# A change to a kernel

A Trainium2 kernel in raw Bass. Each change is traced through the code before it is run; then its result is given, and at the end why.

## The inputs

From the reference program:

~~~python
D_MODEL = 1024
BATCH = 1
SEQ = 256
DEPTH = 2
N_EVEN = (DEPTH + 1) // 2
N_ODD = DEPTH // 2
EPS = 1e-6
GRID_W = 64
MEM_LEN = 256
MEM_HEADS = 4
MEM_HEAD_DIM = 64
MEM_WIDTH = MEM_HEADS * MEM_HEAD_DIM
NA_HEADS = 12
NA_HEAD_DIM = 64
NA_WIDTH = NA_HEADS * NA_HEAD_DIM
NA_WIN_ROWS = 8
NA_WIN_COLS = 16
NA_QBLOCK = 16
NA_BAND = 32
GLA_HEADS = 4
GLA_DK = 96
GLA_DV = 192
GLA_KW = GLA_HEADS * GLA_DK
GLA_VW = GLA_HEADS * GLA_DV
GLA_GATE_RANK = 16
GLA_GATE_NORM = 16.0
GLA_CHUNK = 64
D_FF = 2816
N_EXPERTS = 8
TOP_K = 2
D_FF_EXPERT = 3584
MOE_BLOCK = 256
MIX_WIDTH = NA_WIDTH + MEM_WIDTH
EVEN_IN = 3 * NA_WIDTH + MEM_WIDTH
ODD_IN = 2 * GLA_KW + 2 * GLA_VW + 2 * GLA_GATE_RANK + MEM_WIDTH
kernel_name = "hybrid_natten_gla_moe_encoder"
_drawn_inputs = setup_inputs
def setup_inputs(seed: int = 0) -> dict:
    key = jax.random.key(seed)
    ks = iter(jax.random.split(key, 32))
    D = D_MODEL
    def nrm(shape, scale):
        return scale * jax.random.normal(next(ks), shape, jnp.float32)
    def gain(shape):
        return 1.0 + nrm(shape, 0.02)
    return {
        "x": nrm((BATCH, SEQ, D), 1.0),
        "mem": nrm((BATCH, MEM_LEN, D), 1.0),
        "even_norm1": gain((N_EVEN, D)),
        "even_w_in": nrm((N_EVEN, D, EVEN_IN), D ** -0.5),
        "even_rpb": nrm((N_EVEN, NA_HEADS, 2 * NA_WIN_ROWS - 1, 2 * NA_WIN_COLS - 1), 0.2),
        "even_w_out": nrm((N_EVEN, MIX_WIDTH, D), MIX_WIDTH ** -0.5),
        "even_norm2": gain((N_EVEN, D)),
        "even_w_gate": nrm((N_EVEN, D, D_FF), D ** -0.5),
        "even_w_up": nrm((N_EVEN, D, D_FF), D ** -0.5),
        "even_w_down": nrm((N_EVEN, D_FF, D), D_FF ** -0.5),
        "odd_norm1": gain((N_ODD, D)),
        "odd_w_in": nrm((N_ODD, D, ODD_IN), D ** -0.5),
        "odd_w_gk_fwd": nrm((N_ODD, GLA_GATE_RANK, GLA_KW), GLA_GATE_RANK ** -0.5),
        "odd_b_gk_fwd": nrm((N_ODD, GLA_KW), 0.1),
        "odd_w_gk_bwd": nrm((N_ODD, GLA_GATE_RANK, GLA_KW), GLA_GATE_RANK ** -0.5),
        "odd_b_gk_bwd": nrm((N_ODD, GLA_KW), 0.1),
        "odd_g_norm": gain((N_ODD, GLA_DV)),
        "odd_w_out": nrm((N_ODD, MIX_WIDTH, D), MIX_WIDTH ** -0.5),
        "odd_norm2": gain((N_ODD, D)),
        "odd_w_router": nrm((N_ODD, D, N_EXPERTS), D ** -0.5),
        "odd_w_gate": nrm((N_ODD, N_EXPERTS, D, D_FF_EXPERT), D ** -0.5),
        "odd_w_up": nrm((N_ODD, N_EXPERTS, D, D_FF_EXPERT), D ** -0.5),
        "odd_w_down": nrm((N_ODD, N_EXPERTS, D_FF_EXPERT, D), D_FF_EXPERT ** -0.5),
        "mem_norm": gain((D,)),
        "w_mem_kv": nrm((D, 2 * MEM_WIDTH), D ** -0.5),
        "final_norm": gain((D,)),
    }
def setup_inputs(seed=0):
    import zlib
    import numpy as np
    out = dict(_drawn_inputs(seed))
    spreads = {}
    factors = {'even_norm1': 2.964,
     'odd_b_gk_fwd': 17.678,
     'mem_norm': 8.0,
     'final_norm': 21.973,
     'even_norm2': 5.982,
     'odd_w_gk_fwd': 7.024,
     'odd_w_gk_bwd': 8.0,
     'odd_b_gk_bwd': 8.0,
     'odd_g_norm': 59.508,
     'odd_norm2': 8.0,
     'odd_norm1': 2.762}
    for name, (base, spread) in spreads.items():
        noise = np.random.default_rng([zlib.crc32(name.encode()), seed]).standard_normal(out[name].shape)
        drawn = base * np.exp(spread * noise) if base else spread * noise
        out[name] = __import__('jax').numpy.asarray(drawn.astype(out[name].dtype))
    for name, factor in factors.items():
        out[name] = (out[name] * factor).astype(out[name].dtype)
    return out
~~~

## The kernel

This version passes the check below. Parts that the changes do not touch are left out, as marked.

~~~python
from contextlib import ExitStack
import concourse.bass as bass
from concourse import mybir
ALU = mybir.AluOpType
ACT = mybir.ActivationFunctionType
F32 = mybir.dt.float32
F32R = mybir.dt.float32r
I32 = mybir.dt.int32
AX_X = mybir.AxisListType.X
P = 128
D = 1024
T = 256
TT = T // P
KD = D // P
EPS = 1e-6
HEAD = 64
# ... lines 17 to 23 left out
GH, DK, DV = 4, 96, 192
KW, VW = GH * DK, GH * DV
CH = 64
NCH = T // CH
RANK = 16
# ... lines 29 to 33 left out
CUT = 3
# ... lines 35 to 37 left out
FC = 512
# ... lines 39 to 50 left out
S_OUT0 = S_IN0 + N_IN0
S_FF = S_OUT0 + N_OUT
# ... lines 53 to 59 stand in the diff
def moe_pieces(j):
    found = []
# ... lines 62 to 80 left out
def mix_tile(item):
    return item // 2 if item < 16 else 6 + (item - 16) // 2
# ... lines 83 to 85 left out
    same = (i // CH) == (j // CH)
# ... lines 87 to 115 left out
def build(nc, col, tables, shifts, x, mem, gains, rpb, gate_aug, g_norm, router, mem_kv, even_in, even_out,
          even_gate, even_up, even_down, odd_in, odd_out, exp_gate, exp_up, exp_down, out):
    with ExitStack() as ctx:
        def sb(name, shape, dt=F32):
            return ctx.enter_context(nc.sbuf_tensor(name, shape, dt))
        def sem(name):
            return ctx.enter_context(nc.semaphore(name))
        ps = ctx.enter_context(nc.psum_tensor("ps", [P, 8, 512], F32))
# ... lines 124 to 128 left out
        xt_hi = sb("xt_hi", [P, KD, T], F32R)
        xt_lo = sb("xt_lo", [P, KD, T], F32R)
        hT_hi = sb("hT_hi", [P, 2, 512], F32R)
        hT_lo = sb("hT_lo", [P, 2, 512], F32R)
        gain = sb("gain", [P, D])
        cst = sb("cst", [P, max(a + n for a, n in col.values())])
        mkT = sb("mkT", [P, 2, T])
        mv = sb("mv", [P, 2, 256])
# ... lines 137 to 140 left out
        gnb = sb("gnb", [P, DV])
# ... lines 142 to 150 left out
        def take(n):
            a = top[0]
            top[0] += n
            assert top[0] <= ARENA, top[0]
            return arena[:, a:a + n]
# ... lines 156 to 158 left out
        ident, iota = const("ident"), const("iota")
# ... lines 160 to 170 left out
        qg = take(GH * T).rearrange("p (h t) -> p h t", h=GH)
        kg = take(GH * T).rearrange("p (h t) -> p h t", h=GH)
# ... lines 173 to 179 stand in the diff
        qe_at = top[0]
        qe = take(2 * GH * T).rearrange("p (d x) -> p d x", d=2)
# ... lines 182 to 184 left out
        decay = take(2 * GH * NCH).rearrange("p (d n) -> p d n", d=2)
        gss = take(3 * 2 * GH).rearrange("p (x n) -> p x n", x=3)
        junk = arena[:, qe_at - 2 * DV:qe_at].rearrange("p (b n) -> p b n", b=2)
# ... lines 188 to 199 stand in the diff
        silu_sb = take(2 * 512).rearrange("p (b n) -> p b n", b=2)
        hid = take(2 * 512).rearrange("p (b n) -> p b n", b=2)
        pick = take(TT * P).rearrange("p (t s) -> p t s", t=TT)
# ... lines 203 to 208 left out
        def moe_raw(j):
# ... lines 210 to 213 left out
            for where, i, halves in moe_pieces(j):
                pieces.append((at, flat[where][:, HALF * i:HALF * (i + halves)]))
                at += HALF * halves
            return pieces
# ... lines 218 to 224 stand in the diff
            return ps[:, 4 + (first_bank + 2 * c + t) % 4, :]
        top[0] = r_at
# ... lines 227 to 236 left out
        def STATE_PS(d, k):
            bank, place = ((0, 0), (1, 0), (0, 1))[k] if d == 0 else ((1, 1), (2, 0), (5, 0))[k]
# ... lines 239 to 241 left out
        hi_ready, lo_ready, slot_done = sem("hi_ready"), sem("lo_ready"), sem("slot_done")
        tables_in, rpb_in, mem_in, x_in, gain_in = (
            sem("tables_in"), sem("rpb_in"), sem("mem_in"), sem("x_in"), sem("gain_in"))
        gnorm_in, router_in, gate_w_in, stored = (
            sem("gnorm_in"), sem("router_in"), sem("gate_w_in"), sem("stored"))
        half_ready, zT_ones, at_zeroed = sem("half_ready"), sem("zT_ones"), sem("at_zeroed")
        sumsq_ready, eps_added, rstd_ready, xn_ready = (
            sem("sumsq_ready"), sem("eps_added"), sem("rstd_ready"), sem("xn_ready"))
        turned, xt_hi_ready, xt_lo_ready = sem("turned"), sem("xt_hi_ready"), sem("xt_lo_ready")
        kv_copied_a, kv_copied_v = sem("kv_copied_a"), sem("kv_copied_v")
        rp_zeroed, rp_parts, bias_mm, bias_ready = sem("rp_zeroed"), sem("rp_parts"), sem("bias_mm"), sem("bias_ready")
        in0_copied_a, in0_copied_v = sem("in0_copied_a"), sem("in0_copied_v")
        scores_done, scores_max, probs_exp, probs_ready, probs_turned, probsT_ready, heads_done = (
            sem("scores_done"), sem("scores_max"), sem("probs_exp"), sem("probs_ready"),
            sem("probs_turned"), sem("probsT_ready"), sem("heads_done"))
        mix_hi, mix_lo, out_bank, out_added = sem("mix_hi"), sem("mix_lo"), sem("out_bank"), sem("out_added")
# ... lines 258 to 265 stand in the diff
            sem("exps_done"), sem("diff_ready"), sem("qk_ready"))
        kd_exp, kd_ready, kd_turned, kdt_ready = (
            sem("kd_exp"), sem("kd_ready"), sem("kd_turned"), sem("kdt_ready"))
        state_done, states_ready, at_done, at_ready, o_done, o_squared, o_ms, o_rstd, o_ready = (
            sem("state_done"), sem("states_ready"), sem("at_done"), sem("at_ready"), sem("o_done"),
            sem("o_squared"), sem("o_ms"), sem("o_rstd"), sem("o_ready"))
        sgn_ready, o_turned = sem("sgn_ready"), sem("o_turned")
        rt_cut = sem("rt_cut")
# ... lines 274 to 287 left out
        def _(sp):
# ... lines 289 to 322 left out
            for c in range(FF_N + 1):
                if c < FF_N:
                    put(ff_slot("gate", c), g3[:, :, FF_W * c:FF_W * (c + 1)])
                    put(ff_slot("up", c), u3[:, :, FF_W * c:FF_W * (c + 1)])
                if c >= 1:
# ... lines 328 to 338 stand in the diff
            def expert_loads(base, e, count=UNIT_SLOTS, first_unit=False):
# ... lines 340 to 342 left out
                for c in range(NC):
                    for half in range(2):
                        cols = slice(FC * c, FC * (c + 1))
# ... lines 346 to 377 left out
        def _(act):
            cut = [0]
            def high_to(last):
                while cut[0] <= last:
                    n = cut[0]
                    w = slot_width(n)
                    if n < S_MOE:
                        act.wait_ge(landed[n % RAW], 16 * (n // RAW + 1))
                    else:
                        act.wait_ge(moe_land[n - S_MOE], 16)
                    if n >= CUT:
                        act.wait_ge(slot_done, n - CUT + 1)
                    act.activation(w_hi[:, n % CUT, 0:w], raw[:, n % RAW, 0:w], ACT.Copy).then_inc(hi_ready, 1)
                    cut[0] += 1
            def products(n):
                high_to(n + CUT)
                act.wait_ge(slot_done, n + 1)
            def mean_squares(i, src, pieces):
                for t, n in pieces:
                    cols = slice(512 * n, 512 * (n + 1))
# ... lines 398 to 405 left out
            def attention(first, n, s, pT, steps):
                for step in steps:
                    if step < n:
                        i = first + step
                        act.wait_ge(scores_max, i + 1)
                        for t in range(2):
                            act.activation(s[:, i % 3, t, :], s[:, i % 3, t, :], ACT.Exp,
                                           bias=stat[:, i, t, 0:1],
                                           accum_out=stat[:, i, t, 1:2]).then_inc(probs_exp, 1)
                    if 2 <= step < n + 2:
                        i = first + step - 2
# ... lines 417 to 428 stand in the diff
            high_to(0)
# ... lines 430 to 433 left out
            act.wait_ge(slot_done, 2)
            for b in range(2):
                act.activation(mkT[:, b, :], ps[:, 4 + b, 0:T], ACT.Copy).then_inc(kv_copied_a, 1)
# ... lines 437 to 463 left out
            for c in range(FF_N):
# ... lines 465 to 470 left out
                if c >= 2:
                    act.wait_ge(slot_done, ff_slot("down", c - 2) + 1)
                act.activation(hT_hi[:, c % 2, :], hid[:, c % 2, :], ACT.Copy).then_inc(ff_hi, 1)
            high_to(S_IN1 - 2 + CUT)
            for q, piece in enumerate(BY_TOKEN):
# ... lines 476 to 502 stand in the diff
            for i in range(4):
# ... lines 504 to 530 stand in the diff
                               ps[:, b, :].rearrange("p (k t) -> p k t", k=2), ACT.Copy).then_inc(mix_hi, 1)
            for i in range(GH):
                if i == GH - 1:
# ... lines 534 to 605 left out
        def _(pool):
# ... lines 607 to 609 left out
            def inverse_root(i, pieces):
                for t in range(TT):
# ... lines 612 to 616 left out
                    pool.tensor_tensor(rstd[:, k:k + 1], ss[:, k, 0:1], mhalf[:, 0:1], ALU.pow
                                       ).then_inc(rstd_ready, 1)
# ... lines 619 to 627 stand in the diff
                pool.wait_ge(o_squared, TT * (i + 1))
                k = slice(TT * i, TT * (i + 1))
                pool.tensor_scalar(gss[:, 1, k], gss[:, 0, k], 1.0 / DV, EPS, ALU.mult, ALU.add).then_inc(o_ms, 1)
# ... lines 631 to 635 left out
        def _(dve):
# ... lines 637 to 643 left out
            def low_to(last):
                while cut[0] <= last:
                    n = cut[0]
                    w = slot_width(n)
                    dve.wait_ge(hi_ready, n + 1)
                    dve.tensor_tensor(w_lo[:, n % CUT, 0:w], raw[:, n % RAW, 0:w],
                                      w_hi[:, n % CUT, 0:w].bitcast(F32), ALU.subtract).then_inc(lo_ready, 1)
                    cut[0] += 1
            def products(n):
                low_to(n + CUT)
                dve.wait_ge(slot_done, n + 1)
# ... lines 655 to 669 left out
            def attention(first, n, s, pairs0, steps):
                for step in steps:
                    if step < n:
                        i = first + step
                        dve.wait_ge(scores_done, i + 1)
                        if step >= 3:
                            dve.wait_ge(probs_turned, i - 2)
                        for t in range(2):
                            src = ps[:, score_bank(i), T * t:T * (t + 1)]
                            if i < NA_HEADS:
                                x0 = i * NDR + 2 - 2 * t
                                mark(dve.scalar_tensor_tensor(
                                    s[:, i % 3, t, :], src, float(HEAD) ** -0.5,
                                    bias[:, x0:x0 + ROWS, :].rearrange("p x c -> p (x c)"), ALU.mult, ALU.add))
                            else:
                                mark(dve.tensor_scalar(s[:, i % 3, t, :], src, float(HEAD) ** -0.5, None, ALU.mult))
                        settle()
                        dve.tensor_reduce(stat[:, i, :, 0], s[:, i % 3], AX_X, ALU.max,
                                          negate=True).then_inc(scores_max, 1)
                    if 1 <= step <= n:
                        i = first + step - 1
                        dve.wait_ge(probs_exp, 2 * i + 2)
                        mark(dve.reciprocal(stat[:, i, :, 2], stat[:, i, :, 1]))
                        settle()
                        for t in range(2):
                            dve.tensor_scalar(s[:, i % 3, t, :], s[:, i % 3, t, :], stat[:, i, t, 2:3], None,
                                              ALU.mult).then_inc(probs_ready, 1)
# ... lines 697 to 704 stand in the diff
                    for t in range(TT):
                        if t == 0:
                            dve.wait_ge(out_bank, banks + c + 1)
                        else:
                            dve.wait_ge(slot_done, slot0 + 2 * c + 2)
                        hs = h[:, t, 512 * c:512 * (c + 1)]
                        dve.tensor_tensor(hs, hs, out_ps(first_bank, c, t), ALU.add).then_inc(out_added, 1)
# ... lines 712 to 776 left out
            for q, (t, n) in enumerate(BY_TOKEN):
                if q < 3:
                    dve.wait_ge(ff_bank, q + 1)
                else:
                    dve.wait_ge(slot_done, S_IN1)
                hs = h[:, t, 512 * n:512 * (n + 1)]
# ... lines 783 to 833 stand in the diff
                for t in range(TT):
                    dve.scalar_tensor_tensor(o1[:, t, c], o_ps(i, t), gss[:, 2, TT * i + t:TT * i + t + 1],
                                             sg[:, t, c], ALU.mult, ALU.mult).then_inc(o_ready, 1)
# ... lines 837 to 840 left out
            for i in range(GH):
# ... lines 842 to 859 left out
                for half in range(2):
                    r = slice(CH * half, CH * (half + 1))
# ... lines 862 to 877 stand in the diff
                    dve.wait_ge(sgn_ready, 1)
# ... lines 879 to 972 left out
            with dve.Fori(0, n_more + E) as u:
# ... lines 974 to 1007 left out
                for n in range(2):
                    k = slice(4 * n, 4 * n + 4)
                    dve.wait_ge(y_hi_ready, u * 2 + (n + 1))
                    dve.tensor_tensor(y_lo[:, k, :], ps[:, 5 + n, :].rearrange("p (k t) -> p k t", k=4),
                                      y_hi[:, k, :].bitcast(F32), ALU.subtract).then_inc(y_lo_ready, 1)
                for q, (t, n) in enumerate(BY_HALF):
                    hs = h[:, t, 512 * n:512 * (n + 1)]
                    dve.wait_ge(scattered, u * 4 + (q + 1))
                    dve.scalar_tensor_tensor(hs, ps[:, q, :], u_wt[:, t, bass.ds(u, 1)], hs, ALU.mult, ALU.add
                                             ).then_inc(h_added, 1)
                low_unit(UNIT_SLOTS - 2 + CUT)
# ... lines 1019 to 1028 stand in the diff
            def part(pair, *idx):
                return [a[(slice(None),) + idx] for a in pair]
            xt = (xt_hi, xt_lo)
            hT = (hT_hi, hT_lo)
            def turn(i):
                for t in range(TT):
                    for k in range(KD):
                        if k % 4 == 0:
                            pe.wait_ge(xn_ready, 4 * i + 2 * t + k // 4 + 1)
                        o = T * (k % 2) + P * t
# ... lines 1039 to 1045 stand in the diff
                    pe.wait_ge(lo_ready, n + 1)
                    if fresh is not None:
                        pe.wait_ge(*fresh[half])
                    for g, (dst, form, tok, cols) in enumerate(groups):
                        if before_last is not None and half == 0 and g == len(groups) - 1:
                            before_last()
# ... lines 1052 to 1061 stand in the diff
            all_t = slice(0, T)
            tok = [slice(P * t, P * (t + 1)) for t in range(TT)]
            def norm_halves(i):
                return [(xt_lo_ready, 4 * i + 2), (xt_lo_ready, 4 * i + 4)]
            def attention(first, n, pT, q_of, k_of, v_of, pairs0, steps):
                ahead = 1 if first == 0 else 0
                for step in steps:
                    if step < n:
                        i = first + step
                        r = slice(HEAD * (i % 2), HEAD * (i % 2) + HEAD)
                        banks = 4 if first == 0 else 2
                        if step >= banks:
                            pe.wait_ge(scores_max, i - banks + 1)
                        for t in range(TT):
                            ins = pe.matmul(ps[:, score_bank(i), T * t:T * (t + 1)], q_of(i)[r, tok[t]], k_of(i)[r, :],
                                            start=True, stop=True)
                        ins.then_inc(scores_done, 1)
# ... lines 1079 to 1103 stand in the diff
                for g in range(g0, g1):
                    if g >= 2:
# ... lines 1106 to 1146 left out
            attention(*attention0, range(0, 2))
            project(S_IN0 + 8, gs, halves=range(1, 2))
# ... lines 1149 to 1159 stand in the diff
                if c < FF_N:
                    for kind in ("gate", "up"):
# ... lines 1162 to 1174 left out
                if c >= 1:
# ... lines 1176 to 1180 left out
                    for t in range(TT):
                        for half in range(2):
# ... lines 1183 to 1186 left out
                                           i == 0 and j == 0, i == FF_N - 1 and j == 1)
                            if i == FF_N - 1 and (t, half) != BY_TOKEN[-1]:
# ... lines 1189 to 1234 stand in the diff
                    for t in range(TT):
# ... lines 1236 to 1248 stand in the diff
                        n = k if d == 0 else 3 - k
                        r = slice(CH * (n % 2), CH * (n % 2) + CH)
# ... lines 1251 to 1253 left out
            def chunk_products(i):
                for t in range(TT):
                    for d in range(2):
# ... lines 1257 to 1263 stand in the diff
                pe.wait_ge(o_ready, TT * (b + 2))
                for k in (2 * b, 2 * b + 1):
                    for t in range(TT):
# ... lines 1267 to 1279 stand in the diff
                    state_products(i + 1)
                pe.wait_ge(states_ready, 2 * (i + 1))
# ... lines 1282 to 1286 left out
                for t in range(TT):
                    c0 = DV * t
                    pe.matmul(ps[:, 6 + i % 2, c0:c0 + DV], at[:, i % 2, t, :], v1[:, t, DV * i:DV * (i + 1)],
                              start=True, stop=False, skip_group_check=True)
                    for d in range(2):
                        for half in range(2):
# ... lines 1293 to 1295 left out
                            if 0 <= k <= 2:
                                ins = pe.matmul(ps[CH * half:CH * half + CH, 6 + i % 2, c0:c0 + DV],
                                                qe[0:DK, d, o:o + CH], state_bufs[i % 2][0:DK, d, k, :],
# ... lines 1299 to 1305 stand in the diff
            for k in range(KD):
                if k % 2 == 0:
# ... lines 1308 to 1432 left out
~~~

## The check

Each version is built for the chip and then run in the instruction-level simulator with its race detector on. The run must end, and the outputs must be finite and agree with the reference within bounds. A version can fail by a data race, a semaphore race, a deadlock, NaN or inf, wrong values, a read of memory that it has not written, or a refusal by the build. The simulator fills memory that was never written with NaN and refuses most reads of bytes that still belong to an earlier tile.

## Change 1, to the kernel above

~~~diff
--- before.py
+++ after.py
@@ -53,7 +53,9 @@
 S_IN1 = S_FF + N_FF
 S_OUT1 = S_IN1 + N_IN1
 S_MOE = S_OUT1 + N_OUT
-IN1_COLS = [(0, KW), (KW, KW)] + [(2 * KW + 384 * i, 384) for i in range(4)] + [(2 * KW + 2 * VW, 2 * RANK + 256)]
+IN1_COLS = ([(2 * KW + 2 * VW, 2 * RANK + 256), (0, KW), (KW, KW)]
+            + [(2 * KW + VW + 384 * i, 384) for i in range(2)] + [(2 * KW + 384 * i, 384) for i in range(2)])
+I_Z, I_Q, I_K, I_G, I_V = S_IN1, S_IN1 + 2, S_IN1 + 4, S_IN1 + 6, S_IN1 + 10
 BY_TOKEN = [(t, n) for t in range(TT) for n in range(2)]
 BY_HALF = [(t, n) for n in range(2) for t in range(TT)]
 BIAS_A, BIAS_B, BIAS_GROUPS = 4, 6, -(-GRID_W // 7)
@@ -173,7 +175,6 @@
         v1 = take(TT * VW).rearrange("p (t n) -> p t n", t=TT)
         sg = take(TT * VW).rearrange("p (t n) -> p t n", t=TT)
         qm1 = take(2 * T).rearrange("p (i t) -> p i t", i=2)
-        z_sb = take(TT * 32).rearrange("p (t n) -> p t n", t=TT)
         glog = take(2 * TT * KW).rearrange("p (d t n) -> p d t n", d=2, t=TT)
         kdt = glog
         bt = take(2 * GH * T).rearrange("p (d x) -> p d x", d=2)
@@ -188,12 +189,12 @@
         state_bufs = [states, arena[:, qe_at - 2 * GH * T:qe_at - 2 * GH * T + 6 * DV].rearrange(
             "p (d k n) -> p d k n", d=2, k=3)]
         top[0] = qe_at
-        s_b = take(3 * 2 * T).rearrange("p (b t m) -> p b t m", b=3, t=2)
         pT_b = states[:].rearrange("p d k n -> p (d k n)")[:, 0:4 * T].rearrange("p (b j q) -> p b j q", b=2, j=2)
         top[0] = ke_at
         gk_w = take(2 * KW)
-        zT = take(2 * T).rearrange("p (d t) -> p d t", d=2)
+        zT = take(T)
         xn_flat = xn[:].rearrange("p t d -> p (t d)")
+        s_b = xn_flat[:, 0:3 * 2 * T].rearrange("p (b t m) -> p b t m", b=3, t=2)
         o1 = xn_flat[:, 0:TT * VW].rearrange("p (t n) -> p t n", t=TT)
         at = xn_flat[:, TT * VW:TT * VW + 2 * TT * P].rearrange("p (b t s) -> p b t s", b=2, t=TT)
         top[0] = 0
@@ -218,7 +219,14 @@
         def cum_ps(d):
             return ps[0:DK, 6 - 2 * d:8 - 2 * d, :].rearrange("p b (n c) -> p (b n) c", c=CH)
         def score_bank(i):
-            return (0, 1, 6, 7)[i % 4] if i < 16 else i % 2
+            return (0, 1, 6, 7)[i % 4] if i < 16 else 4 + i % 2
+        def probs_bank(i):
+            return 2 + i % 2 if i < 16 else 6
+        def pair_bank(i):
+            return 4 + i // 2 % 2 if i < 16 else 3
+        def mix_dst(pair, i):
+            mem1 = (i - 16) // 2
+            return pair[0][:, mix_tile(i), :] if i < 16 else pair[1][:, 0, T * mem1:T * (mem1 + 1)]
         def o_ps(i, t):
             return ps[:, 6 + i % 2, DV * t:DV * (t + 1)]
         def out_ps(first_bank, c, t):
@@ -258,8 +266,8 @@
         ff_silu, ff_hid, ff_hi, ff_lo, ff_bank, ff_added = (
             sem("ff_silu"), sem("ff_hid"), sem("ff_hi"), sem("ff_lo"), sem("ff_bank"), sem("ff_added"))
         in1_copied_a, in1_copied_v = sem("in1_copied_a"), sem("in1_copied_v")
-        zT_done, zT_ready, gate_done, gate_abs, gate_exp, gate_ln, gate_ready = (
-            sem("zT_done"), sem("zT_ready"), sem("gate_done"), sem("gate_abs"), sem("gate_exp"),
+        gk_zeroed, zT_ready, gate_done, gate_abs, gate_exp, gate_ln, gate_ready = (
+            sem("gk_zeroed"), sem("zT_ready"), sem("gate_done"), sem("gate_abs"), sem("gate_exp"),
             sem("gate_ln"), sem("gate_ready"))
         cum_done, blast_ready, decay_ready, exps_done, diff_ready, qk_ready = (
             sem("cum_done"), sem("blast_ready"), sem("decay_ready"),
@@ -328,11 +336,14 @@
                     put(ff_slot("down", c - 1), d3[:, 2 * (c - 1):2 * c, :])
                 if c == 3:
                     next_gain(3)
+                    sp.wait_ge(gk_zeroed, 1)
+                    for d in range(2):
+                        cols = slice(KW * d, KW * (d + 1))
+                        sp.dma_start(gk_w[RANK * d:RANK * (d + 1), cols], gate_aug[0:RANK, cols]).then_inc(gate_w_in, 16)
+                    sp.dma_start(gk_w[2 * RANK:2 * RANK + 1, :], gate_aug[RANK:RANK + 1, :]).then_inc(gate_w_in, 16)
             for i, (c0, width) in enumerate(IN1_COLS):
                 halves(S_IN1 + 2 * i, odd_in, c0, width)
                 if i == 2:
-                    sp.wait_ge(ff_added, 4)
-                    sp.dma_start(gk_w[0:RANK + 1, :], gate_aug).then_inc(gate_w_in, 16)
                     next_gain(4)
             for c in range(2):
                 halves(S_OUT1 + 2 * c, odd_out, 512 * c, 512)
@@ -417,12 +428,12 @@
                         act.wait_ge(probs_turned, i + 1)
                         if step >= 4:
                             act.wait_ge(heads_done, i - 1)
-                        act.activation(pT[:, i % 2].rearrange("p j q -> p (j q)"), ps[:, 2 + i % 2, :],
+                        act.activation(pT[:, i % 2].rearrange("p j q -> p (j q)"), ps[:, probs_bank(i), :],
                                        ACT.Copy).then_inc(probsT_ready, 1)
                     if step >= 4 and step % 2 == 0:
                         i = first + step - 3
                         act.wait_ge(heads_done, i + 1)
-                        act.activation(xt_hi[:, mix_tile(i), :], ps[:, 4 + i // 2 % 2, 0:T],
+                        act.activation(mix_dst((xt_hi, hT_hi), i), ps[:, pair_bank(i), 0:T],
                                        ACT.Copy).then_inc(mix_hi, 1)
             act.wait_ge(mem_in, 16)
             mean_squares(0, mem_sb, BY_TOKEN)
@@ -476,27 +487,12 @@
                 act.wait_ge(ff_added, q + 1)
                 mean_squares(3, h, [piece])
             turned_high(3)
-            products(S_IN1 + 1)
-            for i in (0, 2):
-                act.activation(qg[0:DK, i, :], ps[0:DK, 4 + i, 0:T], ACT.Copy,
-                               scale=float(DK) ** -0.5).then_inc(in1_copied_a, 1)
-            products(S_IN1 + 3)
-            for i in (0, 2):
-                act.activation(kg[0:DK, i, :], ps[0:DK, i, 0:T], ACT.Copy).then_inc(in1_copied_a, 1)
-            for c in range(2):
-                products(S_IN1 + 4 + 2 * c + 1)
-                act.activation(v1[:, 0, 384 * c:384 * (c + 1)], ps[:, 4 + 2 * c, 0:384],
-                               ACT.Copy).then_inc(in1_copied_a, 1)
-            for c in range(2):
-                products(S_IN1 + 8 + 2 * c + 1)
-                for t in range(TT):
-                    act.activation(sg[:, t, 384 * c:384 * (c + 1)], ps[:, 2 * c + t, 0:384],
-                                   ACT.Silu).then_inc(in1_copied_a, 1)
-            products(S_IN1 + 12)
-            act.wait_ge(slot_done, S_IN1 + 14)
-            for t in range(TT):
-                act.activation(z_sb[:, t, :], ps[:, 4 + t, 0:32], ACT.Copy).then_inc(in1_copied_a, 1)
-            attention(16, 4, s_b, pT_b, range(0, 2))
+            def pair_of(x, bank):
+                return ps[0:DK, bank, :].rearrange("p (h t) -> p h t", h=2)
+            products(I_Z + 1)
+            act.activation(qm1.rearrange("p i t -> p (i t)"), ps[:, 5, :], ACT.Copy).then_inc(in1_copied_a, 1)
+            products(I_Q + 1)
+            act.activation(qg[0:DK, 0:2, :], pair_of(qg, 0), ACT.Copy, scale=float(DK) ** -0.5).then_inc(in1_copied_a, 1)
             for i in range(4):
                 act.wait_ge(gate_done, i + 1)
                 act.activation(glog[:, i // 2, i % 2, :], ps[:, 4 + i, 0:KW], ACT.Abs).then_inc(gate_abs, 1)
@@ -504,27 +500,42 @@
                 g = glog[:, i // 2, i % 2, :]
                 act.wait_ge(gate_abs, i + 1)
                 act.activation(g, g, ACT.Exp, scale=-1.0).then_inc(gate_exp, 1)
-            attention(16, 4, s_b, pT_b, range(2, 3))
             for i in range(4):
                 g = glog[:, i // 2, i % 2, :]
                 act.wait_ge(gate_exp, i + 1)
                 act.activation(g, g, ACT.Ln, bias=1.0).then_inc(gate_ln, 1)
-            attention(16, 4, s_b, pT_b, range(3, 6))
+            products(I_K + 1)
+            act.activation(kg[0:DK, 0:2, :], pair_of(kg, 2), ACT.Copy).then_inc(in1_copied_a, 1)
             for d in range(2):
-                if d == 1:
-                    attention(16, 4, s_b, pT_b, range(6, 7))
                 act.wait_ge(diff_ready, d + 1)
                 act.activation(bt[0:DK, d], bt[0:DK, d], ACT.Exp).then_inc(kd_exp, 1)
-            for d in (1, 0):
+            for d in range(2):
                 for dst, sign in ((qe, 1.0), (ke, -1.0)):
                     act.activation(dst[0:DK, d].rearrange("p (n c) -> p n c", c=CH), cum_ps(d), ACT.Exp,
                                    scale=sign).then_inc(exps_done, 1)
                 act.activation(decay[0:DK, d], blast[0:DK, d], ACT.Exp).then_inc(decay_ready, 1)
-                if d == 1:
-                    for i in range(4):
-                        act.wait_ge(kd_turned, i + 1)
-                        act.activation(kdt[:, i // 2, i % 2, :], ps[:, i, 0:KW], ACT.Copy).then_inc(kdt_ready, 1)
-            high_to(S_IN1 + 13 + CUT)
+            def gates_silu(c):
+                products(I_G + 2 * c + 1)
+                act.activation(sg[:, :, 384 * c:384 * (c + 1)], ps[:, 2 * c:2 * c + 2, 0:384],
+                               ACT.Silu).then_inc(in1_copied_a, 1)
+            gates_silu(0)
+            for d in range(2):
+                act.wait_ge(kd_turned, 2 * d + 2)
+                act.activation(kdt[:, d], ps[:, 4 + 2 * d:6 + 2 * d, 0:KW], ACT.Copy).then_inc(kdt_ready, 1)
+            gates_silu(1)
+            attention(16, 4, s_b, pT_b, range(0, 1))
+            high_to(I_V + CUT)
+            attention(16, 4, s_b, pT_b, range(1, 2))
+            act.wait_ge(slot_done, I_V + 2)
+            act.activation(v1[:, 0, 0:384], ps[:, 0, 0:384], ACT.Copy).then_inc(in1_copied_a, 1)
+            high_to(I_V + 1 + CUT)
+            attention(16, 4, s_b, pT_b, range(2, 3))
+            high_to(I_V + 2 + CUT)
+            attention(16, 4, s_b, pT_b, range(3, 4))
+            act.wait_ge(slot_done, I_V + 4)
+            act.activation(v1[:, 0, 384:768], ps[:, 2, 0:384], ACT.Copy).then_inc(in1_copied_a, 1)
+            attention(16, 4, s_b, pT_b, range(4, 7))
+            high_to(I_V + 3 + CUT)
             def heads_high(b):
                 act.wait_ge(o_turned, b + 1)
                 act.activation(xt_hi[:, 2 * b:2 * b + 2, :],
@@ -619,9 +630,10 @@
             inverse_root(0, BY_TOKEN)
             inverse_root(1, BY_TOKEN)
             inverse_root(2, BY_HALF)
+            pool.wait_ge(out_added, 4)
+            nc.gpsimd.memset(gk_w[0:2 * RANK], 0.0).then_inc(gk_zeroed, 1)
+            nc.gpsimd.memset(zT[2 * RANK:2 * RANK + 1], 1.0).then_inc(zT_ones, 1)
             inverse_root(3, BY_TOKEN)
-            pool.wait_ge(ff_added, 4)
-            nc.gpsimd.memset(zT[0:32], 1.0).then_inc(zT_ones, 1)
             pool.wait_ge(turned, 16)
             nc.gpsimd.memset(at, 0.0).then_inc(at_zeroed, 1)
             for i in range(GH):
@@ -697,8 +709,8 @@
                     if step >= 5 and step % 2 == 1:
                         i = first + step - 4
                         dve.wait_ge(mix_hi, pairs0 + step // 2 - 1)
-                        dve.tensor_tensor(xt_lo[:, mix_tile(i), :], ps[:, 4 + i // 2 % 2, 0:T],
-                                          xt_hi[:, mix_tile(i), :].bitcast(F32), ALU.subtract).then_inc(mix_lo, 1)
+                        dve.tensor_tensor(mix_dst((xt_lo, hT_lo), i), ps[:, pair_bank(i), 0:T],
+                                          mix_dst((xt_hi, hT_hi), i).bitcast(F32), ALU.subtract).then_inc(mix_lo, 1)
             def add_out(slot0, banks, first_bank):
                 for c in range(2):
                     low_to(slot0 + 2 * c + CUT)
@@ -783,51 +795,53 @@
                 dve.tensor_tensor(hs, hs, ps[:, 4 + 2 * t + n, :], ALU.add).then_inc(ff_added, 1)
             norm(3, h)
             turned_low(3)
-            products(S_IN1 + 1)
-            for i in (1, 3):
-                dve.tensor_scalar(qg[0:DK, i, :], ps[0:DK, 4 + i, 0:T], float(DK) ** -0.5, None,
-                                  ALU.mult).then_inc(in1_copied_v, 1)
-            products(S_IN1 + 3)
-            for i in (1, 3):
-                dve.tensor_copy(kg[0:DK, i, :], ps[0:DK, i, 0:T]).then_inc(in1_copied_v, 1)
-            for c in range(2):
-                products(S_IN1 + 4 + 2 * c + 1)
-                dve.tensor_copy(v1[:, 1, 384 * c:384 * (c + 1)], ps[:, 4 + 2 * c + 1, 0:384]).then_inc(in1_copied_v, 1)
-            products(S_IN1 + 11)
-            low_to(S_IN1 + 12 + CUT)
-            dve.wait_ge(slot_done, S_IN1 + 14)
-            for i in range(2):
-                dve.tensor_copy(qm1[:, i, :], ps[:, 6 + i, 0:T]).then_inc(in1_copied_v, 1)
-            dve.wait_ge(zT_done, 1)
-            dve.wait_ge(zT_ones, 1)
-            dve.tensor_copy(zT[0:RANK], ps[0:RANK, 4, :].rearrange("p (d t) -> p d t", d=2)).then_inc(zT_ready, 1)
-            attention(16, 4, s_b, 8, range(0, 3))
+            products(I_Z + 1)
+            dve.tensor_copy(zT[0:2 * RANK], ps[0:2 * RANK, 4, 0:T]).then_inc(zT_ready, 1)
+            products(I_Q + 1)
+            dve.tensor_scalar(qg[0:DK, 2:4, :], ps[0:DK, 1, :].rearrange("p (h t) -> p h t", h=2), float(DK) ** -0.5,
+                              None, ALU.mult).then_inc(in1_copied_v, 1)
             for i in range(4):
                 g = glog[:, i // 2, i % 2, :]
                 dve.wait_ge(gate_ln, i + 1)
                 dve.scalar_tensor_tensor(g, ps[:, 4 + i, 0:KW], 0.0, g, ALU.min, ALU.subtract
                                          ).then_inc(gate_ready, 1)
-            attention(16, 4, s_b, 8, range(3, 5))
-            def kd_times_k(d):
-                dve.wait_ge(kd_exp, d + 1)
-                dve.tensor_tensor(bt[0:DK, d], bt[0:DK, d], kg[0:DK].rearrange("p h t -> p (h t)"),
-                                  ALU.mult).then_inc(kd_ready, 1)
+            products(I_K + 1)
+            dve.tensor_copy(kg[0:DK, 2:4, :], ps[0:DK, 3, :].rearrange("p (h t) -> p h t", h=2)).then_inc(in1_copied_v, 1)
             for d in range(2):
-                if d == 1:
-                    attention(16, 4, s_b, 8, range(5, 8))
-                    kd_times_k(0)
                 dve.wait_ge(cum_done, 2 * d + 2)
                 dve.tensor_copy(blast[0:DK, d], cum_ps(d)[:, :, CH - 1 if d == 0 else 0]).then_inc(blast_ready, 1)
                 dve.wait_ge(blast_ready, d + 1)
                 dve.tensor_tensor(bt[0:DK, d].rearrange("p (n c) -> p n c", c=CH),
                                   blast[0:DK, d].unsqueeze(2).broadcast_to([DK, GH * NCH, CH]), cum_ps(d),
                                   ALU.subtract).then_inc(diff_ready, 1)
-            kd_times_k(1)
-            for d in (1, 0):
+            dve.wait_ge(in1_copied_a, 3)
+            for d in range(2):
+                dve.wait_ge(kd_exp, d + 1)
+                dve.tensor_tensor(bt[0:DK, d], bt[0:DK, d], kg[0:DK].rearrange("p h t -> p (h t)"),
+                                  ALU.mult).then_inc(kd_ready, 1)
+            for d in range(2):
                 for x, (dst, src) in enumerate(((qe, qg), (ke, kg))):
-                    dve.wait_ge(exps_done, 2 * (1 - d) + x + 1)
+                    dve.wait_ge(exps_done, 2 * d + x + 1)
                     dve.tensor_tensor(dst[0:DK, d], dst[0:DK, d], src[0:DK].rearrange("p h t -> p (h t)"),
                                       ALU.mult).then_inc(qk_ready, 1)
+            low_to(I_G + 3 + CUT)
+            attention(16, 4, s_b, 8, range(0, 1))
+            low_to(I_V + CUT)
+            dve.wait_ge(gnorm_in, 16)
+            sg8 = sg.rearrange("p t (h n) -> p (t h) n", n=DV)
+            dve.wait_ge(in1_copied_a, 5)
+            dve.tensor_tensor(sg8, sg8, gnb[:].unsqueeze(1).broadcast_to([P, TT * GH, DV]),
+                              ALU.mult).then_inc(sgn_ready, 1)
+            attention(16, 4, s_b, 8, range(1, 2))
+            dve.wait_ge(slot_done, I_V + 2)
+            dve.tensor_copy(v1[:, 1, 0:384], ps[:, 1, 0:384]).then_inc(in1_copied_v, 1)
+            low_to(I_V + 1 + CUT)
+            attention(16, 4, s_b, 8, range(2, 3))
+            low_to(I_V + 2 + CUT)
+            attention(16, 4, s_b, 8, range(3, 4))
+            dve.wait_ge(slot_done, I_V + 4)
+            dve.tensor_copy(v1[:, 1, 384:768], ps[:, 7, 0:384]).then_inc(in1_copied_v, 1)
+            attention(16, 4, s_b, 8, range(4, 8))
             def o_norm(i):
                 c = slice(DV * i, DV * (i + 1))
                 dve.wait_ge(o_rstd, i + 1)
@@ -862,16 +876,10 @@
                     for d, mask in enumerate((mask_f, mask_b)):
                         dve.copy_predicated(
                             at[r, i % 2, :, r], mask[r, r].unsqueeze(1).broadcast_to([CH, TT, CH]),
-                            ps[r, 3 + i % 2, P * d:P * (d + 1)].rearrange("p (t c) -> p t c", t=TT)
+                            ps[r, 4 - i % 2, P * d:P * (d + 1)].rearrange("p (t c) -> p t c", t=TT)
                         ).then_inc(at_ready, 1)
                         if d == 0:
                             dve.wait_ge(at_ready, 4 * i + 2 * half + 1)
-                if i == 0:
-                    dve.wait_ge(gnorm_in, 16)
-                    sg8 = sg.rearrange("p t (h n) -> p (t h) n", n=DV)
-                    dve.wait_ge(in1_copied_a, 12)
-                    dve.tensor_tensor(sg8, sg8, gnb[:].unsqueeze(1).broadcast_to([P, TT * GH, DV]),
-                                      ALU.mult).then_inc(sgn_ready, 1)
                 if i == 1:
                     low_to(S_IN1 + 13 + CUT)
                 if i >= 1:
@@ -1019,10 +1027,10 @@
             norm(5, h)
         @block.tensor
         def _(pe):
-            def mul3(dst, a, b, start, stop):
-                pe.matmul(dst, a[0], b[0], start=start, stop=False)
-                pe.matmul(dst, a[0], b[1], start=False, stop=False)
-                return pe.matmul(dst, a[1], b[0], start=False, stop=stop)
+            def mul3(dst, a, b, start, stop, shared=False):
+                pe.matmul(dst, a[0], b[0], start=start, stop=False, skip_group_check=shared)
+                pe.matmul(dst, a[0], b[1], start=False, stop=False, skip_group_check=shared)
+                return pe.matmul(dst, a[1], b[0], start=False, stop=stop, skip_group_check=shared)
             def slot(n, k):
                 w = slot_width(n)
                 return [a[:, n % CUT, 0:w].rearrange("p (k n) -> p k n", k=k) for a in (w_hi, w_lo)]
@@ -1039,7 +1047,12 @@
                         ins = pe.transpose(ps[:, k // 2, o:o + P], xn[:, t, P * k:P * (k + 1)], ident)
                         if t == 1 and k % 2 == 1:
                             ins.then_inc(turned, 1)
-            def project(n0, groups, fresh=None, bank_done=None, halves=range(2), before_last=None):
+            def tokens_of(k, tok):
+                return part(xt, k, tok)
+            def mixed_of(k, tok):
+                return part(xt, k, tok) if k < 6 else part(hT, 0, slice(T * (k - 6) + tok.start, T * (k - 6) + tok.stop))
+            def project(n0, groups, fresh=None, bank_done=None, halves=range(2), before_last=None, second=(),
+                        left=tokens_of):
                 for half in halves:
                     n = n0 + half
                     w = slot(n, 4)
@@ -1052,10 +1065,10 @@
                         for k4 in range(4):
                             k = 4 * half + k4
                             a = part(w, k4, cols)
-                            b = part(xt, k, tok)
+                            b = left(k, tok)
                             if form == "by token":
                                 a, b = b, a
-                            ins = mul3(dst, a, b, k == 0, k == KD - 1)
+                            ins = mul3(dst, a, b, k == 0 and g not in second, k == KD - 1, shared=bool(second))
                         if bank_done is not None and half == 1 and g < len(groups) - 1:
                             ins.then_inc(bank_done, 1)
                     ins.then_inc(slot_done, 1)
@@ -1079,25 +1092,27 @@
                     if 2 + ahead <= step < n + 2 + ahead:
                         i = first + step - 2 - ahead
                         pe.wait_ge(probs_ready, 2 * i + 2)
-                        if i >= first + 2:
+                        if first == 0 and i >= first + 2:
                             pe.wait_ge(probsT_ready, i - 1)
+                        if first == 16 and i >= first + 1:
+                            pe.wait_ge(probsT_ready, i)
                         s = s_a if first == 0 else s_b
                         for t in range(TT):
                             for j in range(2):
                                 o = T * j + P * t
-                                ins = pe.transpose(ps[:, 2 + i % 2, o:o + P], s[:, i % 3, t, P * j:P * (j + 1)],
+                                ins = pe.transpose(ps[:, probs_bank(i), o:o + P], s[:, i % 3, t, P * j:P * (j + 1)],
                                                    ident)
                         ins.then_inc(probs_turned, 1)
                     if step >= 3 + ahead:
                         i = first + step - 3 - ahead
                         r = slice(HEAD * (i % 2), HEAD * (i % 2) + HEAD)
                         pe.wait_ge(probsT_ready, i + 1)
-                        if first == 16 and i % 2 == 0:
-                            pe.wait_ge(gate_ready, (i - first) // 2 + 1)
-                        if i >= first + 4 and i % 2 == 0:
-                            pe.wait_ge(mix_lo, pairs0 + (i - first) // 2 - 1)
+                        if first == 0 and i >= 4 and i % 2 == 0:
+                            pe.wait_ge(mix_lo, pairs0 + i // 2 - 1)
+                        if first == 16 and i == 18:
+                            pe.wait_ge(mix_lo, pairs0 + 1)
                         for j in range(2):
-                            ins = pe.matmul(ps[r, 4 + i // 2 % 2, 0:T], v_of(i, j), pT[:, i % 2, j, :],
+                            ins = pe.matmul(ps[r, pair_bank(i), 0:T], v_of(i, j), pT[:, i % 2, j, :],
                                             start=(j == 0), stop=(j == 1))
                         ins.then_inc(heads_done, 1)
             def bias_products(g0, g1):
@@ -1149,11 +1164,11 @@
             pe.wait_ge(in0_copied_a, 10)
             pe.wait_ge(in0_copied_v, 10)
             attention(*attention0, range(2, 20))
-            def project_out(slot0, first_bank, fresh, before_last=None):
+            def project_out(slot0, first_bank, fresh, before_last=None, left=tokens_of):
                 for c in range(2):
                     project(slot0 + 2 * c, [(out_ps(first_bank, c, t), "by token", tok[t], slice(0, 512))
                                             for t in range(TT)], fresh=fresh if c == 0 else None,
-                            bank_done=out_bank, before_last=before_last if c == 0 else None)
+                            bank_done=out_bank, before_last=before_last if c == 0 else None, left=left)
             project_out(S_OUT0, 2, [(mix_lo, 4), (mix_lo, 8)])
             turn(2)
             for c in range(FF_N + 1):
@@ -1189,46 +1204,25 @@
                                 ins.then_inc(ff_bank, 1)
                     ins.then_inc(slot_done, 1)
             turn(3)
-            for part_i, b0 in ((0, 4), (1, 0)):
-                project(S_IN1 + 2 * part_i,
-                        [(ps[0:DK, b0 + i, 0:T], "by feature", all_t, slice(DK * i, DK * (i + 1)))
-                         for i in range(GH)], fresh=norm_halves(3) if part_i == 0 else None)
-            for c in range(4):
-                b0 = (4 + 2 * c) % 8
-                pe.wait_ge(in1_copied_a, 2 if c < 2 else 4)
-                pe.wait_ge(in1_copied_v, 2 if c < 2 else 4)
-                project(S_IN1 + 4 + 2 * c, [(ps[:, b0 + t, 0:384], "by token", tok[t], slice(0, 384))
-                                            for t in range(TT)])
-            pe.wait_ge(in1_copied_a, 6)
-            pe.wait_ge(in1_copied_v, 6)
-            project(S_IN1 + 12,
-                    [(ps[:, 4 + t, 0:2 * RANK], "by token", tok[t], slice(0, 2 * RANK)) for t in range(TT)]
-                    + [(ps[:, 6 + i, 0:T], "by feature", all_t, slice(32 + P * i, 32 + P * (i + 1)))
-                       for i in range(2)])
-            pe.wait_ge(in1_copied_a, 12)
-            pe.wait_ge(in1_copied_v, 8)
-            for d in range(2):
-                for t in range(TT):
-                    ins = pe.matmul(ps[0:RANK, 4, T * d + P * t:T * d + P * (t + 1)],
-                                    z_sb[:, t, RANK * d:RANK * (d + 1)], ident, start=True, stop=True)
-            ins.then_inc(zT_done, 1)
-            attention1 = (16, 4, pT_b, lambda i: qm1[:, (i - 16) // 2, :], lambda i: mkT[:, (i - 16) // 2, :],
-                          lambda i, j: mv[:, j, HEAD * (i - 16):HEAD * (i - 15)], 8)
-            attention(*attention1, range(0, 2))
+            project(I_Z, [(ps[0:2 * RANK, 4, 0:T], "by feature", all_t, slice(0, 2 * RANK))]
+                    + [(ps[:, 5, T * i:T * (i + 1)], "by feature", all_t, slice(32 + P * i, 32 + P * (i + 1)))
+                       for i in range(2)], fresh=norm_halves(3), second=(2,))
+            def by_head(n0, b0):
+                project(n0, [(ps[0:DK, b0 + i // 2, T * (i % 2):T * (i % 2 + 1)], "by feature", all_t,
+                              slice(DK * i, DK * (i + 1))) for i in range(GH)], second=(1, 3))
+            by_head(I_Q, 0)
             pe.wait_ge(zT_ready, 1)
-            pe.wait_ge(gate_w_in, 16)
+            pe.wait_ge(zT_ones, 1)
+            pe.wait_ge(in1_copied_a, 1)
+            pe.wait_ge(gate_w_in, 48)
             for i in range(4):
                 d, t = i // 2, i % 2
-                pe.matmul(ps[:, 4 + i, 0:KW], zT[0:RANK + 1, d, tok[t]], gk_w[0:RANK + 1, KW * d:KW * (d + 1)],
+                pe.matmul(ps[:, 4 + i, 0:KW], zT[0:2 * RANK + 1, tok[t]], gk_w[0:2 * RANK + 1, KW * d:KW * (d + 1)],
                           start=True, stop=True).then_inc(gate_done, 1)
-            attention(*attention1, range(2, 4))
+            by_head(I_K, 2)
             pe.wait_ge(gate_ready, 4)
             for i in range(4):
                 d = i // 2
-                if i == 2:
-                    attention(*attention1, range(4, 7))
-                if i >= 2:
-                    pe.wait_ge(mix_lo, 9 + i - 2)
                 tri = const("tri_f" if d == 0 else "tri_b")
                 for hh in range(2):
                     hd = 2 * (i % 2) + hh
@@ -1236,13 +1230,33 @@
                         ins = pe.matmul(ps[0:DK, 6 - 2 * d + i % 2, T * hh + P * t:T * hh + P * (t + 1)],
                                         glog[:, d, t, DK * hd:DK * (hd + 1)], tri, start=True, stop=True)
                 ins.then_inc(cum_done, 1)
+            def by_token(n0, banks, halves=range(2)):
+                project(n0, [(ps[:, banks[t], 0:384], "by token", tok[t], slice(0, 384)) for t in range(TT)],
+                        halves=halves)
+            pe.wait_ge(in1_copied_a, 2)
+            pe.wait_ge(in1_copied_v, 1)
+            by_token(I_G, (0, 1))
+            pe.wait_ge(exps_done, 4)
             for i in range(4):
                 d, t = i // 2, i % 2
                 pe.wait_ge(kd_ready, d + 1)
                 for hd in range(GH):
                     o = T * hd + P * t
-                    ins = pe.transpose(ps[:, i, DK * hd:DK * (hd + 1)], bt[0:DK, d, o:o + P], ident[0:DK, 0:DK])
+                    ins = pe.transpose(ps[:, 4 + i, DK * hd:DK * (hd + 1)], bt[0:DK, d, o:o + P], ident[0:DK, 0:DK])
                 ins.then_inc(kd_turned, 1)
+            pe.wait_ge(in1_copied_a, 3)
+            pe.wait_ge(in1_copied_v, 2)
+            by_token(I_G + 2, (2, 3))
+            attention1 = (16, 4, pT_b, lambda i: qm1[:, (i - 16) // 2, :], lambda i: mkT[:, (i - 16) // 2, :],
+                          lambda i, j: mv[:, j, HEAD * (i - 16):HEAD * (i - 15)], 8)
+            pe.wait_ge(kdt_ready, 2)
+            attention(*attention1, range(0, 1))
+            pe.wait_ge(in1_copied_a, 5)
+            for c, banks in enumerate(((0, 1), (2, 7))):
+                for half in range(2):
+                    by_token(I_V + 2 * c, banks, halves=range(half, half + 1))
+                    attention(*attention1, range(2 * c + half + 1, 2 * c + half + 2))
+            attention(*attention1, range(5, 7))
             def state_products(i):
                 for d in range(2):
                     for k in range(3):
@@ -1257,7 +1271,7 @@
                         for half in range(2):
                             o = T * i + P * t + CH * half
                             c0 = P * d + CH * t
-                            ins = pe.matmul(ps[CH * half:CH * half + CH, 3 + i % 2, c0:c0 + CH],
+                            ins = pe.matmul(ps[CH * half:CH * half + CH, 4 - i % 2, c0:c0 + CH],
                                             ke[0:DK, d, o:o + CH], qe[0:DK, d, o:o + CH], start=True, stop=True)
                 ins.then_inc(at_done, 1)
             def turn_heads(b):
@@ -1267,13 +1281,16 @@
                         o = T * (k % 2) + P * t
                         ins = pe.transpose(ps[:, b, o:o + P], o1[:, t, P * k:P * (k + 1)], ident)
                 ins.then_inc(o_turned, 1)
-            pe.wait_ge(kdt_ready, 4)
+            pe.wait_ge(in1_copied_a, 7)
+            pe.wait_ge(in1_copied_v, 4)
             state_products(0)
             pe.wait_ge(qk_ready, 4)
             chunk_products(0)
             for i in range(GH):
                 if i + 1 < GH:
-                    if i >= 1:
+                    if i == 0:
+                        pe.wait_ge(mix_lo, 10)
+                    else:
                         pe.wait_ge(at_ready, 4 * i)
                     chunk_products(i + 1)
                     pe.wait_ge(states_ready, 2 * (i + 1))
@@ -1299,7 +1316,7 @@
                                                 start=False, stop=True, skip_group_check=True)
                 ins.then_inc(o_done, 1)
             turn_heads(1)
-            project_out(S_OUT1, 0, [(mix_lo, 12), (mix_lo, 13)], before_last=lambda: turn_heads(2))
+            project_out(S_OUT1, 0, [(mix_lo, 12), (mix_lo, 13)], before_last=lambda: turn_heads(2), left=mixed_of)
             turn(4)
             pe.wait_ge(rt_cut, 2)
             pe.wait_ge(xt_hi_ready, 20)
~~~

### Trace

1. Hunks in order.
- `IN1_COLS` reordered: z plus memory query, q, k, two gate blocks, two v blocks. With s = `S_IN1`: I_Z=s, I_Q=s+2, I_K=s+4, I_G=s+6, I_V=s+10.
- `z_sb` removed; `s_b` moves into `xn_flat[:, 0:1536]`; `zT` shrinks to T columns.
- Items 16..19: score banks 4/5, `probs_bank` 6, `pair_bank` 3; `mix_dst` goes to `hT_hi`/`hT_lo`.
- `zT_done` becomes `gk_zeroed`.
- SP: three DMAs into `gk_w` at c==3; `gate_w_in` totals 48.
- ACT: new order of copies; `in1_copied_a` runs 1 qm1, 2 qg, 3 kg, 4 and 5 silu, 6 and 7 v1.
- Pool: memsets of `gk_w[0:32]` and `zT[32:33]` after `out_added` 4.
- DVE: `in1_copied_v` runs 1 qg, 2 kg, 3 and 4 v1; `sg8` product moved; chunk bank `4 - i % 2`.
- PE: `second` and `left` in `project`; new bank plan; `mix_lo` 10 wait; `mixed_of`.

2. Shared banks. In `by_head`, group 0 has `start` at k=0; group 1 (in `second`) has none. The Trainium skill, "PSUM — Partial Sum Buffer", states that one first matmul clears the written bits of the whole bank on its quadrants, and a later group on disjoint columns then overwrites. Columns are 0:256 and 256:512, partitions 0:96 in both. No second start hits the bank in half 1. Bank 5 in `project(I_Z)` follows the same pattern with g=1 and g=2. The sums are sound.

3. Gate product. `gk_w` rows 0:16 hold forward weights in columns 0:384, rows 16:32 backward weights in columns 384:768, row 32 the bias; the remaining blocks are zero. `zT[0:32]` is copied from bank 4, row 32 is ones. The contraction over 33 rows gives the old values. PE waits `zT_ready`, `zT_ones`, `gate_w_in` 48 (the full total of three DMAs); the DMAs wait `gk_zeroed`. What else occupies the arena at `ke_at` during the FFN is left out.

4. `gk_w` and `zT` alias `ke`. ACT writes `ke` after `diff_ready`, which follows `cum_done`, `gate_ready` and `gate_done` 4. Ordered.

5. Banks 4..7 in sequence. The gate matmuls overwrite bank 4 after `zT_ready` and bank 5 after `in1_copied_a` 1. Cumulative sums wait `gate_ready` 4, which follows `gate_ln` and so the Abs reads. The kd transposes wait `exps_done` 4 and `kd_ready`, which follow all reads of `cum_ps` by ACT and DVE (`diff_ready` through `kd_exp`). Scores of item 16 wait `kdt_ready` 2. ACT reads `cum_ps(0)` (banks 6, 7) after `diff_ready` 2, so DVE has finished both. No collision.

6. Banks 0..3. `by_head(I_K, 2)` writes banks 2, 3, last read by `turned_high(3)`/`turned_low(3)`, covered by `norm_halves(3)`. `by_token(I_G, (0, 1))` waits a=2, v=1; `by_token(I_G + 2, (2, 3))` waits a=3, v=2. `I_V` into banks 0, 1 and `I_V + 2` into 2, 7 come after a=5, and bank 7 after `kdt_ready` 2. Bank 3 for pair 16 is written at step 3, after a=5. Each reader is waited for.

7. `kdt = glog`. ACT writes it after `kd_turned`, whose transposes follow the cumulative matmuls on PE; the same skill page states matmuls complete in program order. Closed.

8. `kg[0:DK, 2:4]` is written by DVE with `in1_copied_v` 2 and read by DVE in the `bt` product. Question: is this same-engine read ordered? Between them stands `dve.wait_ge(blast_ready, d + 1)`, a wait on a later DVE instruction, and `kd_exp` follows `diff_ready`, also a later DVE increment. The VectorE queue is strict FIFO by that page, so the chain closes it. `kg[0:2]` from ACT is covered by `in1_copied_a` 3, and `qg[0:2]` by the same count.

9. Deadlock check on slots, CUT=3. `high_to(m)` needs `slot_done` m-2. ACT `products(I_K + 1)` cuts up to s+8 and waits `slot_done` s+6; PE finishes I_K without needing anything later from ACT. DVE `products(I_K + 1)` sits after `gate_ready` 4; PE needs `lo_ready` for slot s+5 before that wait: DVE `products(I_Q + 1)` cut up to s+6, before the gate loop. Slot s+6 is ready; s+7 comes from `products(I_K + 1)`. `by_token(I_G)` completes, `slot_done` = s+8.
Slot s+9: ACT `gates_silu(0)` runs `high_to(s+10)`, needing `slot_done` s+8, met. DVE `low_to(I_G + 3 + CUT)` = s+12 cuts s+9 first, after `qk_ready` (needs `exps_done` only). Slot s+11 needs `hi_ready` from `gates_silu(1)`: `high_to(s+12)` needs `slot_done` s+9 and s+10. ACT reaches it after `kd_turned` 4, met earlier. PE finishes s+8 and s+9 in turn. Then PE scores 16; DVE, past s+12, gives `scores_max` 17. `low_to(s+13)` needs `hi_ready` s+14: ACT `high_to(s+13)` comes after its step 0 and needs `slot_done` s+11, which PE gives with slot s+10. No cycle.

10. Attention interleave. PE: slot s+10, step 1 (scores 17), slot s+11, step 2 (scores 18 need `scores_max` 17; transposes of 16 need `probs_ready` 34, DVE step 1, reached after `low_to(s+13)`), slot s+12, step 3 (`scores_max` 18 from DVE step 1; `probs_ready` 36 from DVE step 2, after `low_to(s+14)`, needing `slot_done` s+12; `probsT_ready` 17 from ACT step 2). Step 4 needs `probs_ready` 38 from DVE step 3, which needs `scores_done` 20, `probs_turned` 17 and `low_to(s+15)` with `slot_done` s+13; all precede. Step 5: pair 18 waits `mix_lo` 9 (DVE step 5, after `mix_hi` 9 from ACT step 4, needing `heads_done` 18 from PE step 4); `probs_ready` 40 comes from DVE step 4. Step 6 ends. Bank 6 single-buffering is guarded by `probsT_ready` i.

11. After attention. `state_products(0)` waits a=7, v=4 and writes banks 0, 1, 2, 5 through `STATE_PS`; bank 5's last score read (`scores_max` 20) precedes `probs_ready` 40. `chunk_products(0)` uses bank 4, read last for item 18. `chunk_products(1)` uses bank 3 after `mix_lo` 10. Bank 6 for `o_ps` follows `probsT_ready` 20, bank 7 follows v=4. `pT_b` aliases `states`; state writes follow `state_done`, after the last pair matmul on PE.

12. `s_b` in `xn`. The last reader of `xn` is `turn(3)`, earlier on PE than `scores_done` 17. `at` begins at column TT·VW = 1536, exactly where `s_b` ends. `o1` writes follow `o_done`, after the last probs transposes. No overlap in time.

13. `hT` reuse. ACT writes `hT_hi[:, 0, 0:256]` and `256:512` after `heads_done`, long after the FFN down products. `mixed_of` reads k=6 at columns 0:256 and k=7 at 256:512, matching `mem1` 0 and 1, both F32R. `mix_lo` 12 covers them. `xt_hi` tiles 0..5 are rewritten after `o_turned`, after slot s+13. The `sg8` product waits a=5; `sgn_ready` is still waited for. `junk` and `state_bufs[1]` alias `bt`, read by the kd transposes before PE's state products.

14. Forecast. No printed line gives a certain fault; the counts, banks and slot chain close. The riskiest new access is the early memset and DMA of `gk_w`/`zT` in the arena during the FFN, ordered only by `pool.wait_ge(out_added, 4)` and `gk_zeroed`, with the FFN layout left out. A pass is expected.

Verdict before the run: it passes the check (chance of passing: 66 in 100).

### Result

The version failed with a data race.

~~~text
RaceCondition: Serialization hazard (Pool instruction with Q7 core 2 writing SBUF partitions 32-47 then Pool instruction with Q7 core 0 writing SBUF partitions 32-47): the earlier instruction is Pool instruction #19 and engine Pool is only synchronized with Pool instructions through #18 when the current instruction issues; two Q7 cores both reading, or both writing, the same 16 SBUF partitions at the same time can corrupt data and hang the Pool engine (seen on trn2 hardware). Make the Pool engine wait for the earlier instruction's completion before it issues the current one.
Earlier instruction:
I-2332 :  PL TensorTensor wait:S[eps_added]>=6 out=[dt.float32@rstd_set+5:[[12, 128], [1, 1]]] in=[dt.float32@ss_set+10:[[24, 128], [1, 1]], dt.float32@mhalf_set:[[8, 128], [1, 1]]] op=AluOpType.pow  update:S[rstd_ready]++1
Current instruction:
I-2335 :  PL Memset out=[dt.float32@arena_set+442880:[[13464, 1], [1, 256]]] mode=Const constant=1065353216  update:S[zT_ones]++1
~~~

## Trying a fix

The earlier instruction, #19, is the `pow` of `inverse_root(2, BY_HALF)`: output `rstd_set+5`, all 128 partitions from 0, so Q7 core 2 writes 32-47. The current one is the memset of `zT[2 * RANK:2 * RANK + 1]`: 442880 = 32 * 13464 + 12032, hence start partition 32, and its core 0 serves 32-47. Pool is synchronized only through #18; `out_added` does not cover #19's completion. The change moved this memset's start from 0 to 32. The operations of `inverse_root(3, BY_TOKEN)` after it would likely meet the same mismatch. A repair can wait on both sides or start at partition 0. Filling rows 0:33 from partition 0 cures both, with DVE waiting for `zT_ones` before it overwrites rows 0:32. The printed memsets of `gk_w` and `at` already start at 0.

~~~diff
--- before.py
+++ after.py
@@ -633,5 +633,5 @@
             pool.wait_ge(out_added, 4)
             nc.gpsimd.memset(gk_w[0:2 * RANK], 0.0).then_inc(gk_zeroed, 1)
-            nc.gpsimd.memset(zT[2 * RANK:2 * RANK + 1], 1.0).then_inc(zT_ones, 1)
+            nc.gpsimd.memset(zT[0:2 * RANK + 1], 1.0).then_inc(zT_ones, 1)
             inverse_root(3, BY_TOKEN)
             pool.wait_ge(turned, 16)
@@ -797,4 +797,5 @@
             turned_low(3)
             products(I_Z + 1)
+            dve.wait_ge(zT_ones, 1)
             dve.tensor_copy(zT[0:2 * RANK], ps[0:2 * RANK, 4, 0:T]).then_inc(zT_ready, 1)
             products(I_Q + 1)
~~~

With start partition 0, each Q7 core serves the same partitions in the memset as in its full-width neighbours. The new DVE wait orders the fill before the `zT` copy; PE still waits for `zT_ones` and `zT_ready`, and no count changes. The fill needs only `out_added` 4, so no cycle arises. The wider early write touches the same arena columns as before. A second fault hidden in the new bank and slot order is the main risk. Chance of passing: 68 in 100.

The patched version passed the check.

The pass bears out the cause. The patch cures the fault: the fill keeps each Q7 core on its own partitions, and the DVE wait orders the fill before the copy. PE already awaited `zT_ones` before the gate products. The pair with `inverse_root(3, BY_TOKEN)` rested on left-out lines, neither hunk was tested alone, and the patched version was not run on a chip.

## Why change 1 failed

The rule is in the message: two Q7 cores must not both read, or both write, the same 16 partitions at once, even at different bytes. The Trainium skill, "GPSIMD Engine Reference", adds that consecutive Pool instructions are no barrier between cores. The earlier kernel's `zT[0:32]` fill avoided the mismatch. On trn2 the overlap has been seen to corrupt data and hang the engine; whether the cores meet depends on timing.

The trace in hindsight. No step visited the Pool queue as a sequence. Step 3 says only "row 32 is ones" and checks PE's waits, the consumer side. Step 14 names the right lines, "the early memset and DMA of `gk_w`/`zT` in the arena during the FFN", but fears arena overlap. It never asks whether program order on Pool separates neighbouring Pool instructions.

The diff showed both signs: a fill that no longer starts at partition 0, and its new place between two `inverse_root` calls with no wait on any Pool completion semaphore. The skill's warning about Q7 cores should have raised the question.

The first run proves step 14's "No printed line gives a certain fault" false: the diff prints the fill and no wait before it that covers the preceding `pow`. The `gk_zeroed` it names does order the DMAs after the `gk_w` memset, but Pool does not wait on it before the `zT` fill, so it does not order that fill after the `pow`. Step 8 holds by its waits on later DVE instructions through `blast_ready` and `diff_ready`; the FIFO order it also cites is not completion and would not be enough alone. The slot and semaphore counts of steps 9 to 12 recount correctly, and the patched version, which leaves them as they were, passed.

To carry over. When a change adds or moves a Pool compute instruction, compare its operands' start partitions with those of the Pool instructions before and after it that read, or write, the same partitions, whatever the tensor. Where the starts give one group of 16 partitions to different cores, look for a wait that orders the later instruction after the earlier one's completion, directly or through another engine, or choose starts so that the cores match, as partition 0 does here.
